# A change to a kernel

A Trainium2 kernel in raw Bass. Each change is traced through the code before it is run; then its result is given, and at the end why.

## The inputs

From the reference program:

~~~python
D_MODEL = 1024
BATCH = 1
SEQ = 256
DEPTH = 1
CONV_CH = D_MODEL // 2
CONV_K = 31
CONV_GROUPS = 8
POOL_CH = D_MODEL // 2
POOL_WINDOWS = (2, 4, 8, 16)
N_POOL_GROUPS = len(POOL_WINDOWS)
POOL_GROUP_CH = POOL_CH // N_POOL_GROUPS
POOL_GROUP_OUT = D_MODEL // N_POOL_GROUPS
N_BRANCH = 2
COL_A_VAL = CONV_CH
COL_A_GATE = 2 * CONV_CH
COL_POOL = 2 * CONV_CH + POOL_CH
COL_GATE_A = COL_POOL + D_MODEL
IN_COLS = COL_POOL + N_BRANCH * D_MODEL
D_FF = ((8 * D_MODEL // 3 + 127) // 128) * 128
FFN_K = 3
ALPHA = (2.0 * DEPTH) ** 0.25
BETA = (8.0 * DEPTH) ** -0.25
LN_EPS = 1e-5
N_MOD = 6
DEPTH_2 = 2
N_MIXERS = 3
GDN_DK = 128
GDN_DV = 128
GDN_HEADS = D_MODEL // GDN_DK
GDN_CONV = 4
GDN_CHUNK = 64
GDN_QK = GDN_HEADS * GDN_DK
GDN_V = GDN_HEADS * GDN_DV
GDN_IN = 2 * GDN_QK + 2 * GDN_V + 2 * GDN_HEADS
MOBA_DH = 128
MOBA_HEADS = D_MODEL // MOBA_DH
MOBA_BLOCK = 256
MOBA_TOPK = 3
MOBA_QBLOCK = 16
ROPE_THETA = 500000.0
ROPE_DIMS = MOBA_DH // 4
RET_DK = 256
def setup_inputs(seed=0):
    out = dict(first_inputs(seed))
    for name, value in second_inputs(seed + 1).items():
        if name != "x":
            out[name + "_2"] = value
    return out
def setup_inputs(seed=0):
    import zlib
    import numpy as np
    out = dict(_drawn_inputs(seed))
    spreads = {}
    factors = {'b_ada': 8.0,
     'b_dw_a': 8.0,
     'ln_a_g': 8.0,
     'ln_a_b': 49.013,
     'pool_scale': 8.0,
     'b_dw_f': 8.0,
     'a_norm_g_2': 22.712}
    for name, (base, spread) in spreads.items():
        noise = np.random.default_rng([zlib.crc32(name.encode()), seed]).standard_normal(out[name].shape)
        drawn = base * np.exp(spread * noise) if base else spread * noise
        out[name] = jnp.asarray(drawn.astype(out[name].dtype))
    for name, factor in factors.items():
        out[name] = (out[name] * factor).astype(out[name].dtype)
    return out
~~~

## The kernel

This version passes the check below. Parts that the changes do not touch are left out, as marked.

~~~python
from contextlib import ExitStack
import numpy as np
import concourse.bass as bass
from concourse import mybir
F = mybir.dt.float32
FR = mybir.dt.float32r
ALU = mybir.AluOpType
ACT = mybir.ActivationFunctionType
AX = mybir.AxisListType
P = 128
S = 256
D = 1024
NC = D // P
FF = 22
HEADS = 8
ALPHA1 = 2.0 ** 0.25
ALPHA2 = 4.0 ** 0.25
LN_EPS = 1e-5
NORM_EPS = 1e-6
RAW = 11
SPLIT = 5
NEG = -1e30
VEC = [("b_ada", 48), ("b_dw_a", 4), ("ln_a_g", 4), ("ln_a_b", 4), ("pool_scale", 8), ("ln1_g", 8),
# ... lines 24 to 26 left out
VOFF = {}
# ... lines 28 to 31 left out
NVEC = _n
CST = [("ident", 128), ("tri", 128), ("mstrict", 128), ("caus0", 128), ("caus", 128), ("lev", 7 * 128),
       ("levT1", 128), ("cos", 256), ("sin", 256), ("icnt", 64), ("sel", 240)]
COFF = {}
# ... lines 36 to 39 left out
NCST = _n
MODS = {"sh1": 0, "sc1": 8, "g1": 16, "sh2": 24, "sc2": 32, "g2": 40}
# ... lines 42 to 56 left out
    def swiglu(i):
        out = []
        for j in range(FF):
            out += [(f"w13{i}", j), (f"w13{i}", FF + j)]
            if j >= 2:
                out += [(f"w2{i}", j - 2)]
        return out + [(f"w2{i}", FF - 2), (f"w2{i}", FF - 1)]
# ... lines 64 to 73 left out
PLAN = stream_plan()
def program(nc, wts, vecs, csts, xT, crep, out):
    with ExitStack() as ctx:
        def sb(name, shape, dt=F):
            return ctx.enter_context(nc.sbuf_tensor(name, shape, dt))
        def sem(name):
            return ctx.enter_context(nc.semaphore(name))
# ... lines 81 to 95 left out
        B = [sb(f"B{i}", [P, NC, S]) for i in range(6)]
        st = sb("st", [P, 2, S])
        ev = sb("ev", [P, 4, S])
        fh = sb("fh", [P, 4, S], FR)
        fl = sb("fl", [P, 4, S], FR)
        Z = sb("Z", [P, 24 * 256])
        ypad = Z[:, 0:4 * 288].rearrange("p (g s) -> p g s", g=4)
        sm = sb("sm", [P, 256])
        bank = [ctx.enter_context(nc.psum_tensor(f"ps{i}", [P, 512], F)) for i in range(8)]
        def V(name, i=0, n=1):
            return vec[:, VOFF[name] + i:VOFF[name] + i + n]
        def C(name, a=0, b=None):
            n = dict(CST)[name]
            return cst[:, COFF[name] + a:COFF[name] + (n if b is None else b)]
        ident = C("ident")
        names = ["sync", "gpsimd", "scalar", "tensor", "vector"]
# ... lines 112 to 131 left out
        def pe(waits, make, sig=True):
            return put("tensor", waits, make, sig)
        def act(waits, o, i, f, sig=True, **kw):
            return put("scalar", waits, lambda g: g.activation(o, i, f, **kw), sig)
        def ve(waits, make):
            return put("vector", waits, make)
        def tt(waits, o, a, b, op, e="vector"):
            return put(e, waits, lambda g: g.tensor_tensor(o, a, b, op))
        def MM(o, l, r, start, stop):
            return lambda g: g.matmul(o, l, r, start=start, stop=stop, skip_group_check=True)
        def TR(o, i, idn):
            return lambda g: g.transpose(o, i, idn)
        def RC(o, i):
            return lambda g: g.reciprocal(o, i)
        def RD(o, i, ax, op):
            return lambda g: g.tensor_reduce(o, i, ax, op)
        def SH(o, i):
            return lambda g: g.stream_shuffle(o, i, [(p + 16) % 32 for p in range(32)])
        def ts(waits, o, a, s1, s2, op0, op1=None, e="vector"):
            if op1 is None:
                return put(e, waits, lambda g: g.tensor_scalar(o, a, s1, None, op0))
            return put(e, waits, lambda g: g.tensor_scalar(o, a, s1, s2, op0, op1))
        def stt(waits, o, a, s, b, op0, op1):
            return put("vector", waits, lambda g: g.scalar_tensor_tensor(out=o, in0=a, scalar=s, in1=b, op0=op0,
                                                                         op1=op1))
        def cp(waits, o, i, e="vector"):
            return put(e, waits, lambda g: g.tensor_copy(o, i))
        sent = [0]
# ... lines 160 to 163 left out
        def send(tok):
            i = sent[0]
            if i >= len(PLAN):
                return
            sent[0] += 1
            for t in [tok] if tok else []:
                s, v = t
                if passed["sync"].get(id(s), 0) < v:
                    passed["sync"][id(s)] = v
                    queue["sync"].append(lambda g, s=s, v=v: g.wait_ge(s, v))
            src = wts[i]
            queue["sync"].append(lambda g: g.dma_start(raw[:, i % RAW, :], src).then_inc(raws[i % RAW], 16))
        def landed(i):
            return (raws[i % RAW], 16 * (i // RAW + 1))
        released = {}
        def release(i, tok):
            released[i] = tok
            while sent[0] < len(PLAN) and sent[0] - RAW in released:
                send(released[sent[0] - RAW])
        late = []
        def run_late(force=False):
            while late and (force or late[0][0] + 2 <= len(used)):
                late.pop(0)[1]()
        modtok = {}
        def ada(i, n, r):
            name = ["sh1", "sc1", "g1", "sh2", "sc2", "g2"][MB_ORDER[n // 8]]
            mcol = mod[:, MODS[name] + n % 8:MODS[name] + n % 8 + 1]
            t = put("vector", [landed(i), cstok], lambda g: g.tensor_tensor_reduce(
                r, r, crow[:, :], 1.0, 0.0, ALU.mult, ALU.add, mcol))
            if n % 8 == 7:
                col = MODS[name]
                one = 1.0 if name[:2] == "sc" else 0.0
                modtok[name] = stt([t, t_vec], mod[:, col:col + 8], mod[:, col:col + 8], one, V("b_ada", col, 8),
                                   ALU.add, ALU.add)
            release(i, t)
        def feed_one():
# ... lines 200 to 209 left out
            nsplit[0] += 1
            free = used[j - SPLIT] if j >= SPLIT else None
            a = act([landed(i), free], hi[:, j % SPLIT, :], r, ACT.Copy)
            b = tt([a, landed(i), free], lo[:, j % SPLIT, :], r, hi[:, j % SPLIT, :].bitcast(F), ALU.subtract)
            ready.append(b)
            release(i, b)
            return True
        MB_ORDER = [1, 0, 2, 4, 3, 5]
        def feed():
            for _ in range(2):
                if nsplit[0] - len(used) >= SPLIT or fed[0] >= len(PLAN):
                    return
                while fed[0] < len(PLAN) and not feed_one():
                    pass
        def spin(n):
            for _ in range(n):
                pe([t_ones] + pfree[7], MM(bank[7][:, 0:S], idle[:, 0:P], idle[:, :], True, True), False)
        bg = []
        pfree = {b: [] for b in range(8)}
        def background(n):
            for _ in range(min(n, len(bg))):
                bg.pop(0)()
        order = [u for u in PLAN if u[0] != "ada"]
        def take(kind, n, ahead=0):
            run_late()
            j = len(used) + ahead
            assert order[j] == (kind, n), (order[j], kind, n)
            while nsplit[0] <= j:
                feed()
            return j, hi[:, j % SPLIT, :], lo[:, j % SPLIT, :], ready[j]
        def finish(tok):
            used.append(tok)
        def mm3(o, wh, wl, xh, xl, waits, first, last, sig, flip=False):
            for n, (a, b) in enumerate(((wh, xh), (wh, xl), (wl, xh))):
                l, r = (b, a) if flip else (a, b)
                t = pe(waits if n == 0 else [], MM(
                    o, l, r, start=(first and n == 0), stop=(last and n == 2)),
                    sig and n == 2)
            return t
        def nmaj(kind, n, o, xh, xl, xt, free):
            j, wh, wl, t = take(kind, n)
            for k in range(8):
                w = [t, xt[k]] + (free if k == 0 else [])
                last = mm3(o, wh[:, k * 128:k * 128 + 128], wl[:, k * 128:k * 128 + 128], xh[:, k, :], xl[:, k, :],
                           w, k == 0, k == 7, k == 7)
            finish(last)
            return last
        def acc(b0, n):
            return bank[(b0 + n // 2) % 8][:, (n % 2) * S:(n % 2) * S + S]
        def kmaj(kind, k, b0, xh, xl, xt, first, last, free):
            j, wh, wl, t = take(kind, k)
            toks = []
            for n in range(8):
                w = [t, xt] + (free if n == 0 else [])
                tok = mm3(acc(b0, n), wh[:, n * 128:n * 128 + 128], wl[:, n * 128:n * 128 + 128], xh, xl, w,
                          first and n % 2 == 0, last, n % 2 == 1)
                toks.append(tok)
            toks = [toks[n | 1] for n in range(8)]
            finish(toks[-1])
            return toks
# ... lines 270 to 285 left out
        def bc(a, n):
            return a.unsqueeze(1).to_broadcast([P, n, S])
        def stats_rstd(y, ytoks, nch, one, sq, yc, bm, bv, free):
# ... lines 289 to 294 left out
            for k in range(0, nch, 2):
                c = tt([m] + free, yc[:, k:k + 2, :], y[:, k:k + 2, :], bc(bank[bm][:, 0:S], 2), ALU.subtract)
                q = act([c], sq[:, k:k + 2, :], yc[:, k:k + 2, :], ACT.Square)
                ct += [c, c]
                qs.append(q)
            for k in range(0, nch, 2):
                if k in (0, nch - 2):
                    for kk in (k, k + 1):
                        v = pe([qs[k // 2]], MM(bank[bv][:, 0:S], ones[:, one, :], sq[:, kk, :], start=(kk == 0),
                                                stop=(kk == nch - 1)), kk == nch - 1)
                else:
                    q = tt([qs[k // 2]], sq[:, k, :], sq[:, k, :], sq[:, k + 1, :], ALU.add)
                    v = pe([q], MM(bank[bv][:, 0:S], ones[:, one, :], sq[:, k, :], start=False, stop=False), False)
            if used:
                feed()
            if used:
                spin(38)
            s = act([v], st[:, 0, :], bank[bv][:, 0:S], ACT.Sqrt, bias=eps[:, 0:1])
            r = ve([s], RC(st[:, 1, :], st[:, 0, :]))
            return ct, r, m, v
        def apply_norm(ct, r, nch, yc, gain, bias, o, gtoks=(), oh=None, ol=None, free=()):
            toks = []
            held = []
            def low(kk, v, b):
                toks.append(tt([v, b, *free], ol[:, kk, :], o[:, kk, :], oh[:, kk, :].bitcast(F), ALU.subtract))
            for k in range(0, nch, 2):
                a = tt([r, ct[k]], yc[:, k:k + 2, :], yc[:, k:k + 2, :], bc(st[:, 1, :], 2), ALU.mult)
                late_lows, held = held, []
                for kk in (k, k + 1):
# ... lines 324 to 328 left out
                    if oh is None and kk % 2:
                        v = act([a, *gtoks], o[:, kk, :], yc[:, kk, :], ACT.Identity, scale=gain(kk), bias=bias(kk))
                    else:
                        v = ts([a, *gtoks], o[:, kk, :], yc[:, kk, :], gain(kk), bias(kk), ALU.mult, ALU.add)
                    if oh is not None:
                        held.append((kk, v, b))
                    else:
                        toks.append(v)
            for x in held:
                low(*x)
            return toks
        def norm(y, ytoks, nch, one, sq, yc, bm, bv, free, gain, bias, o, gtoks=(), oh=None, ol=None):
            ct, r, m, v = stats_rstd(y, ytoks, nch, one, sq, yc, bm, bv, free)
            return apply_norm(ct, r, nch, yc, gain, bias, o, gtoks, oh, ol)
        def warm(f):
            act([t_ones], dummy[:, 0:1], ones[:, 2, 0:1], f)
        def split(src, toks, oh, ol, n=NC, free=()):
            out = []
            for k in range(n):
                a = act([toks[k], *free], oh[:, k, :], src[:, k, :], ACT.Copy)
                out.append(tt([a], ol[:, k, :], src[:, k, :], oh[:, k, :].bitcast(F), ALU.subtract))
            return out
        def modcol(name):
            return lambda k: mod[:, MODS[name] + k:MODS[name] + k + 1]
# ... lines 353 to 358 left out
        run_late(True)
        feed()
        ht = apply_norm(ct, r0, 8, B[1], modcol("sc1"), modcol("sh1"), h, [modtok["sc1"], modtok["sh1"]], hh, hl)
        xs = B[2]
        def scale_x(k, toks):
            return act([toks[k]], xs[:, k, :], xa[:, k, :], ACT.Copy, scale=ALPHA1)
        nb = [0]
        early = {}
        def start_tiles(units, banks):
            jobs = []
            for i, (kind, n) in enumerate(units):
                feed()
                b = banks[nb[0] % len(banks)]
                nb[0] += 1
                jobs.append((kind, n, b, take(kind, n, i)))
            for k in range(8):
                for kind, n, b, (j, wh, wl, t) in jobs:
                    w = [t, ht[k]] + (pfree[b] if k == 0 else [])
                    early[kind, n] = (b, mm3(bank[b][:, 0:S], wh[:, k * 128:k * 128 + 128], wl[:, k * 128:k * 128 + 128],
                                             hh[:, k, :], hl[:, k, :], w, k == 0, k == 7, k == 7))
            for kind, n, b, _ in jobs:
                finish(early[kind, n][1])
        def tile_out(kind, n, banks, x=None):
            if (kind, n) in early:
                feed()
                return early.pop((kind, n))
            b = banks[nb[0] % len(banks)]
            nb[0] += 1
            feed()
            t = nmaj(kind, n, bank[b][:, 0:S], hh, hl, ht, pfree[b])
            return b, t
# ... lines 390 to 404 left out
        def conv_tap(i):
            for t in range(4):
                w = V("w_dw_a", t * 31 + i)
                src = ya[:, t, 2 + i:2 + i + S]
                if i == 0:
                    cvt[t] = ts([yt[t], t_vec, pad], cv[:, t, :], src, w, V("b_dw_a", t), ALU.mult, ALU.add)
                else:
                    cvt[t] = stt([cvt[t]], cv[:, t, :], src, w, cv[:, t, :], ALU.mult, ALU.add)
        ndg = [0]
        dused = []
        dtok = {}
        def conv_build(i):
            for t in range(4):
                d = cv[:, 4 + (ndg[0] % 8) // 2, (ndg[0] % 2) * P:(ndg[0] % 2) * P + P]
                fr = [dused[ndg[0] - 8]] if ndg[0] >= 8 else [yt[3], t_cst, t_vec]
                ndg[0] += 1
                dtok[i, t] = d, act(fr, d, ident, ACT.Copy, scale=V("w_dw_a", t * 31 + i))
        def conv_diag(i):
            if i < 30:
                conv_build(i + 1)
            for t in range(4):
                d, a = dtok[i, t]
                dused.append(pe([a, yt[t]], MM(acc(0, t), d, ya[:, t, 2 + i:2 + i + S], i == 16 and t % 2 == 0,
                                               i == 30)))
        def conv_sum():
            for b in range(2):
                a = tt([dused[-1], *cvt], cv[:, 2 * b:2 * b + 2, :], cv[:, 2 * b:2 * b + 2, :],
                       bank[b][:, :].rearrange("p (a b) -> p a b", a=2), ALU.add)
            cvt[:] = [a] * 4
        for i in range(16):
            bg.append(lambda i=i: conv_tap(i))
            if i == 0:
                bg.append(lambda: conv_build(16))
            else:
                bg.append(lambda i=i: conv_diag(15 + i))
        bg.append(conv_sum)
        pu = B[1][:, :, :].rearrange("p c s -> p (c s)")
        up = pu[:, 0:4 * 272].rearrange("p (g s) -> p g s", g=4)
        pz = put("gpsimd", [ht[7]], lambda g: g.memset(up[:, :, 0:16], 0.0))
        ut = []
        for t in range(4):
            b, m = tile_out("in", 8 + t, R4)
            a = act([m, ht[7]], up[:, t, 16:272], bank[b][:, 0:S], ACT.Copy)
            pfree[b] = [a]
            ut.append(a)
            background(2)
        pa, pb_ = B[2], B[3]
        ws = [pa[:, 0:5, :].rearrange("p c s -> p (c s)")[:, 0:1088].rearrange("p (g s) -> p g s", g=4),
              pb_[:, 0:5, :].rearrange("p c s -> p (c s)")[:, 0:1088].rearrange("p (g s) -> p g s", g=4)]
        lv = []
        pst = []
        pooled = h
        ph, plo = fh, fl
        def window(lev):
            src, tk = lv[-1] if lv else (up, ut[3])
            sh = 1 << lev
            dst = ws[lev % 2]
            t1 = tt([tk, pz, ut[3]], dst[:, lev:4, sh:272], src[:, lev:4, sh:272], src[:, lev:4, 0:272 - sh], ALU.add)
            lv.append((dst, cp([tk, t1], dst[:, lev:4, 0:sh], src[:, lev:4, 0:sh])))
        def pool_group(g):
            sgrp = lv[g][0][:, g, 16:272]
            a = tt([lv[3][1], t_cst], pooled[:, g, 0:16], sgrp[:, 0:16], C("icnt", g * 16, g * 16 + 16), ALU.mult)
            b = stt([lv[3][1]], pooled[:, g, 16:S], sgrp[:, 16:S], 0.5 ** (g + 1), up[:, g, 32:272], ALU.mult, ALU.subtract)
            a = tt([a], pooled[:, g, 0:16], pooled[:, g, 0:16], up[:, g, 16:32], ALU.subtract)
            a = act([a, b], ph[:, g, :], pooled[:, g, :], ACT.Copy)
            pst.append(tt([a], plo[:, g, :], pooled[:, g, :], ph[:, g, :].bitcast(F), ALU.subtract))
        for i in range(8):
            bg.insert(2 * i, (lambda i=i: window(i)) if i < 4 else (lambda i=i: pool_group(i - 4)))
        ga = B[4]
        gat = []
        for n in range(8):
            b, m = tile_out("in", 12 + n, R4)
            a = act([m, ht[7]], ga[:, n, :], bank[b][:, 0:S], ACT.Sigmoid)
            pfree[b] = [a]
            gat.append(a)
            background(2)
        feed()
        assert len(pst) == 4
        j, wh, wl, wt = take("pool", 0)
        ybt = []
        yb = B[5]
        for n in range(8):
            b = R4[nb[0] % 4]
            nb[0] += 1
            m = mm3(bank[b][:, 0:S], wh[:, n * 128:n * 128 + 128], wl[:, n * 128:n * 128 + 128], ph[:, n // 2, :],
                    plo[:, n // 2, :], [wt, pst[n // 2], *pfree[b]], True, True, True)
            a = act([m, t_vec], yb[:, n, :], bank[b][:, 0:S], ACT.Copy, scale=V("pool_scale", n))
            pfree[b] = [a]
            ybt.append(a)
        finish(m)
        mg = B[1]
        for n in range(8):
            b, m = tile_out("in", 20 + n, R4)
            a = act([m, yt[n] if n < 4 else ybt[n - 4]], ev[:, n % 4, :], bank[b][:, 0:S], ACT.Sigmoid)
            pfree[b] = [a]
            ybt[n] = tt([a, ybt[n]], yb[:, n, :], yb[:, n, :], ev[:, n % 4, :], ALU.mult)
            background(2)
        background(99)
        yn = B[2]
        at = norm(cv, cvt, 4, 1, B[3], yn, 0, 1, [pst[3], lv[3][1]], lambda k: V("ln_a_g", k), lambda k: V("ln_a_b", k), yn)
        yh, yl = hh[:, 4:8, :], hl[:, 4:8, :]
        gates_done = used[-1]
        s4 = []
        for k in range(4):
            a = act([at[k]], cv[:, k, :], yn[:, k, :], ACT.Silu)
            b = cp([a, gates_done], yh[:, k, :], cv[:, k, :])
            s4.append(tt([b], yl[:, k, :], cv[:, k, :], yh[:, k, :].bitcast(F), ALU.subtract))
        for k in range(4):
            feed()
            toks = kmaj("pw", k, 2, yh[:, k, :], yl[:, k, :], s4[k], k == 0, k == 3,
                        [t for b in R4 for t in pfree[b]])
        mt = []
        for n in range(8):
            a = tt([toks[n], gat[n]], mg[:, n, :], acc(2, n), ga[:, n, :], ALU.mult)
            pfree[2 + n // 2] = [a]
            a = tt([a, ybt[n]], mg[:, n, :], mg[:, n, :], yb[:, n, :], ALU.add)
            a = act([a], hh[:, n, :], mg[:, n, :], ACT.Copy)
            if n:
                mt.append(tt([a0], hl[:, n - 1, :], mg[:, n - 1, :], hh[:, n - 1, :].bitcast(F), ALU.subtract))
            a0 = a
        mt.append(tt([a0], hl[:, 7, :], mg[:, 7, :], hh[:, 7, :].bitcast(F), ALU.subtract))
        xst = [scale_x(k, [t_x] * 8) for k in range(8)]
        for k in range(8):
            if k < 7:
                feed()
            toks = kmaj("out", k, 6, hh[:, k, :], hl[:, k, :], mt[k], k == 0, k == 7,
                        [t for b in (6, 7, 0, 1) for t in pfree[b]])
        def residual(toks, b0, gate, gtok, alpha):
            out = []
            warm(ACT.Sqrt)
            if gate is None:
                for n in range(0, 8, 2):
# ... lines 537 to 542 left out
            for n in range(8):
                t = stt([toks[n], gtok, xst[n]], xa[:, n, :], acc(b0, n), gate(n), xs[:, n, :], ALU.mult, ALU.add)
                out.append(t)
                pfree[(b0 + n // 2) % 8] = [t]
# ... lines 547 to 554 left out
        def scaled(k):
            xst[k] = scale_x(k, x1)
        for k in range(8):
            bg.append(lambda k=k: scaled(k))
        R3 = [4, 5, 6, 7]
        def ffn(kup, kdown, conv):
            ftoks = []
            ffree = []
            def down(j):
                if j < FF - 1:
                    feed()
                fr = [t for b in range(4) for t in pfree[b]] if j == 0 else []
                ts_ = kmaj(kdown, j, 0, fh[:, j % 4, :], fl[:, j % 4, :], ftoks[j], j == 0, j == FF - 1, fr)
                ffree.append(ts_[-1])
                return ts_
            evf = [None] * 4
            start_tiles([(kup, 0), (kup, FF), (kup, 1)], R3)
            for j in range(FF):
                got = []
                for half in (0, 1):
# ... lines 575 to 579 left out
                    if conv:
# ... lines 581 to 585 left out
                        if half == 1:
                            a = act([a], e, e, ACT.Gelu_apprx_tanh)
                    else:
                        a = act([m, evf[slot]], e, p0, ACT.Silu if half == 0 else ACT.Copy)
                        pfree[b] = [a]
                    got.append(a)
                s0, s1 = (2 * j) % 4, (2 * j + 1) % 4
                f = tt(got, ev[:, s0, :], ev[:, s0, :], ev[:, s1, :], ALU.mult)
                fr = [ffree[j - 4]] if j >= 4 else []
                a = act([f] + fr, fh[:, j % 4, :], ev[:, s0, :], ACT.Copy)
                z = tt([a], fl[:, j % 4, :], ev[:, s0, :], fh[:, j % 4, :].bitcast(F), ALU.subtract)
                evf[s0] = z
                evf[s1] = f
                ftoks.append(z)
                if j >= 2:
                    down(j - 2)
                background(1)
            down(FF - 2)
            return down(FF - 1)
# ... lines 605 to 612 left out
        def ba():
            for c in range(2):
                for k in range(8):
                    t = pe([x2[k], t_vec] + pfree[6], MM(
                        bank[6][:, c * 16:c * 16 + 16], xa[:, k, c * 128:c * 128 + 128], V("w_ba", k * 16, 16),
                        start=(c == 0 and k == 0), stop=(k == 7)), k == 7)
            return t
        pba = bank[6][:, 0:32].rearrange("p (c n) -> p c n", c=2)
        def smv(o, n=2):
            return sm[:, o:o + 8 * n].rearrange("p (c n) -> p c n", c=n)
# ... lines 623 to 628 left out
        def conv4(n, dst, b, m, toks):
            p0 = bank[b][:, 0:S]
            w = lambda i: V("a_conv", n * 4 + i)
            a = act([m, t_vec], dst, p0, ACT.Copy, scale=w(3))
            for i in (2, 1, 0):
                d = 3 - i
                a = stt([a, m], dst[:, d:], p0[:, 0:S - d], w(i), dst[:, d:], ALU.mult, ALU.add)
            pfree[b] = [a]
            soon.append(lambda: toks.append(act([a], dst, dst, ACT.Silu)))
            if len(soon) > 1:
                soon.pop(0)()
        def settle():
            while soon:
                soon.pop(0)()
        norms = {}
        def head_norms(dst, sqs, sqb, scale, bsum, bb, key, ready_of, apply):
            def squares(i):
                q = act(ready_of(2 * i) + ready_of(2 * i + 1) + sqs(i), sqb[:, 2 * i:2 * i + 2, :],
                        dst[:, 2 * i:2 * i + 2, :], ACT.Square)
                norms[key, "sq", i] = q
            def sums(i):
                for n in (2 * i, 2 * i + 1):
                    m = pe([norms[key, "sq", i], t_cst] + pfree[bsum], MM(
                        bank[bsum][:, 0:S], C("sel", 112 - 16 * n, 240 - 16 * n), sqb[:, n, :], start=(n == 0),
                        stop=(n == 7)), n % 2 == 1)
                norms[key, "m"] = m
            def root():
                a = act([norms[key, "m"], norms.get("st")], st[:, 0, :], bank[bsum][:, 0:S], ACT.Sqrt,
                        bias=eps[:, 1:2], scale=scale)
                pfree[bsum] = [a]
                norms["st"] = norms[key, "r"] = ve([a, norms.get("rd")], RC(st[:, 1, :], st[:, 0, :]))
            def spread(i):
                for n in (2 * i, 2 * i + 1):
                    m = pe([norms[key, "r"]] + pfree[bb[i % 2]], MM(
                        bank[bb[i % 2]][:, (n % 2) * S:(n % 2) * S + S], ident[:, 16 * n:16 * n + 1].to_broadcast([P, P]),
                        st[:, 1, :], start=(n % 2 == 0), stop=True))
                norms["rd"] = m
                pfree[bb[i % 2]] = [apply(i, m, bank[bb[i % 2]][:, :].rearrange("p (a b) -> p a b", a=2))]
            return ([lambda i=i: squares(i) for i in range(4)], [lambda i=i: sums(i) for i in range(4)], root,
                    [lambda i=i: spread(i) for i in range(4)])
        def l2(dst, toks, scale, sqb, banks, busy, key):
            def apply(i, m, v):
                d = dst[:, 2 * i:2 * i + 2, :]
                toks[2 * i] = toks[2 * i + 1] = stt([m], d, d, scale, v, ALU.mult, ALU.mult)
                return toks[2 * i]
            sq, sm_, root, spread = head_norms(dst, lambda i: busy(), sqb, 1.0, banks[0], banks[1:], key,
                                               lambda n: [toks[n]], apply)
            return sq[0:2] + [sm_[0], sq[2], sm_[1], sq[3], sm_[2], lambda: (sm_[3](), root())] + spread
        qt, kt = [], []
        RQ = [4, 5, 7, 0, 1, 2, 3]
# ... lines 679 to 697 left out
        gcol = smv(32)
        egc = smv(144)
        nbeg = smv(48)
        kdec = smv(160)
        G = {}
        def gates():
            for c in range(2):
                m = pe([gt, t_cst] + pfree[6], MM(
                    bank[6][:, c * 8:c * 8 + 8], C("tri"), gg[:, c, :], start=(c == 0), stop=True))
            G["gc"] = cp([m], gcol, bank[6][:, 0:16].rearrange("p (c n) -> p c n", c=2))
            pfree[6] = [G["gc"]]
        qdec = Z[:, 2048:3072].rearrange("p (n s) -> p n s", n=8)
        def rows(c, q):
            bk = [3, 6][q]
            for i in range(4):
                hd = 4 * q + i
                m = pe([gt, t_cst] + pfree[bk], MM(
                    bank[bk][:, i * P:i * P + P], gg[:, c, hd:hd + 1].to_broadcast([P, P]), C("tri"),
                    start=(i == 0), stop=True), i == 3)
            for i in range(4):
                hd = 4 * q + i
                a = act([m, G["gc"]], gr[:, c, hd, :], bank[bk][:, i * P:i * P + P], ACT.Identity, scale=-1.0,
                        bias=gcol[:, c, hd:hd + 1])
            if c == 0:
                a = act([a], kdec[:, 0, 4 * q:4 * q + 4], gr[:, c, 4 * q:4 * q + 4, P - 1], ACT.Copy, scale=-1.0)
            else:
                qv = qdec[:, 4 * q:4 * q + 4, :].rearrange("p a b -> p (a b)")
                a = act([m], qv, bank[bk][:, :], ACT.Copy)
            pfree[bk] = [a]
            v = gr[:, c, 4 * q:4 * q + 4, :]
            G["x", c, q] = tt([a, t_cst], v, v, C("caus").unsqueeze(1).to_broadcast([P, 4, P]), ALU.min)
        def decays():
            a = act([G["gc"]], egc, gcol, ACT.Exp)
            G["nbeg"] = stt([a, bt], nbeg, egc, -1.0, beta, ALU.mult, ALU.mult)
            G["kdec"] = act([G["x", 0, 1]], kdec[:, 0, :], kdec[:, 0, :], ACT.Exp)
            for c in range(2):
                for q in range(2):
                    v = gr[:, c, 4 * q:4 * q + 4, :]
                    G["D", c, q] = act([G["x", c, q]], v, v, ACT.Exp)
            for q in range(2):
                v = qdec[:, 4 * q:4 * q + 4, :]
                e = act([G["x", 1, q]], v, v, ACT.Exp)
                G["qd", q] = tt([e, qt[4 * q + 3]], v, v, qb[:, 4 * q:4 * q + 4, P:2 * P], ALU.mult)
        lq = l2(qb, qt, 128.0 ** -0.5, B[0], [0, 1, 2], lambda: [], "q")
        rw = [lambda c=c, q=q: rows(c, q) for c in range(2) for q in range(2)]
        bg.extend([settle, lq[0], gates, lq[1], rw[0], lq[2], lq[3], rw[1], lq[4], lq[5], rw[2], lq[6], rw[3]] + lq[7:])
        for n in range(8):
            b, m = tile_out("gdn", 8 + n, R2)
            conv4(8 + n, kb[:, n, :], b, m, kt)
            background(2)
        bg.append(decays)
        bg.extend(l2(kb, kt, 1.0, B[0], [3, 1, 2], lambda: [norms["q", "m"]], "k"))
        bg.insert(0, settle)
        lt = Z[:, 3072:5120].rearrange("p (g i s) -> p g i s", g=4, i=4)
        tm = B[0][:, :, :].rearrange("p a b -> p (a b)").rearrange("p (g i s) -> p g i s", g=4, i=4)
        tT = B[1][:, :, :].rearrange("p a b -> p (a b)").rearrange("p (g i s) -> p g i s", g=4, i=4)
        aT = Z[:, 0:2048].rearrange("p (g i s) -> p g i s", g=4, i=4)
        pm = ev[:, :, :].rearrange("p a b -> p (a b)").rearrange("p (g i s) -> p g i s", g=2, i=4)
        T = {}
        npm = [0]
        BK = [0, 1, 2, 3, 6]
        nbk = [0]
        def nextbank():
            b = BK[nbk[0] % 5]
            nbk[0] += 1
            return b
        def ga_(c, q):
            g_ = 2 * c + q
            b1 = nextbank()
            sl = slice(c * P, c * P + P)
            for i in range(4):
                hd = 4 * q + i
                m = pe([kt[hd]] + pfree[b1], MM(
                    bank[b1][:, i * P:i * P + P], kb[:, hd, sl], kb[:, hd, sl], start=(i == 0), stop=True), i == 3)
            b2 = nextbank()
            for i in range(4):
                hd = 4 * q + i
                m2 = pe([kt[hd], qt[hd]] + pfree[b2], MM(
                    bank[b2][:, i * P:i * P + P], qb[:, hd, sl], kb[:, hd, sl], start=(i == 0), stop=True), i == 3)
            x = pm[:, npm[0] % 2]
            w = T.get(("pm", npm[0] % 2))
            for i in range(4):
                hd = 4 * q + i
                a = stt([m, G["D", c, q], bt, w], x[:, i, :], bank[b1][:, i * P:i * P + P],
                        beta[:, c, hd:hd + 1], gr[:, c, hd, :], ALU.mult, ALU.mult)
            pfree[b1] = [a]
            a = tt([a], x, x, C("mstrict").unsqueeze(1).to_broadcast([P, 4, P]), ALU.mult)
            y = tm[:, g_]
            a2 = tt([a, m2], aT[:, g_], bank[b2][:, :].rearrange("p (i s) -> p i s", i=4), gr[:, c, 4 * q:4 * q + 4, :],
                    ALU.mult)
            pfree[b2] = [a2]
            b3 = nextbank()
            for i in range(4):
                m3 = pe([a, t_cst] + pfree[b3], TR(bank[b3][:, i * P:i * P + P], x[:, i, :], ident),
                        i == 3)
            l = cp([m3], lt[:, g_], bank[b3][:, :].rearrange("p (i s) -> p i s", i=4))
            pfree[b3] = [l]
            b4 = nextbank()
            for i in range(4):
                m4 = pe([a2, t_cst] + pfree[b4], TR(bank[b4][:, i * P:i * P + P], aT[:, g_, i, :],
                                                                           ident), i == 3)
            T["aT", g_] = act([m4], aT[:, g_], bank[b4][:, :].rearrange("p (i s) -> p i s", i=4), ACT.Copy)
            pfree[b4] = [T["aT", g_]]
            idb = ident.unsqueeze(1).to_broadcast([P, 4, P])
            a = tt([a], tm[:, g_], x, C("lev", 0, P).unsqueeze(1).to_broadcast([P, 4, P]), ALU.mult)
            T["T", g_] = tt([a], tm[:, g_], idb, tm[:, g_], ALU.subtract)
            a = tt([l], tT[:, g_], lt[:, g_], C("levT1").unsqueeze(1).to_broadcast([P, 4, P]), ALU.mult)
            T["TT", g_] = tt([a], tT[:, g_], idb, tT[:, g_], ALU.subtract)
            T["L", g_] = l
            T["pm", npm[0] % 2] = T["TT", g_]
            npm[0] += 1
        def level_p(lv_, g_):
            b1 = nextbank()
            for i in range(4):
                m = pe([T["L", g_], T["T", g_]] + pfree[b1], MM(bank[b1][:, i * P:i * P + P], lt[:, g_, i, :],
                                                               tm[:, g_, i, :], start=(i == 0), stop=True), i == 3)
            key = T["slot", g_] = ("pm", npm[0] % 2)
            npm[0] += 1
            a = tt([m, T.get(key), t_cst], pm[:, key[1]], bank[b1][:, :].rearrange("p (i s) -> p i s", i=4),
                   C("lev", lv_ * P, lv_ * P + P).unsqueeze(1).to_broadcast([P, 4, P]), ALU.mult)
            pfree[b1] = [a]
            T["P", g_] = a
        def level_t(lv_, g_):
            a, key = T["P", g_], T["slot", g_]
            x = pm[:, key[1]]
            b3 = nextbank()
            for i in range(4):
                m3 = pe([a, T["TT", g_]] + pfree[b3], MM(bank[b3][:, i * P:i * P + P], x[:, i, :], tT[:, g_, i, :],
                                                        start=(i == 0), stop=True), i == 3)
            m2 = m3
            if lv_ < 6:
                b2 = nextbank()
                for i in range(4):
                    m2 = pe([a, T["TT", g_]] + pfree[b2], MM(bank[b2][:, i * P:i * P + P], tT[:, g_, i, :], x[:, i, :],
                                                            start=(i == 0), stop=True), i == 3)
                T["T", g_] = tt([m2], tm[:, g_], tm[:, g_], bank[b2][:, :].rearrange("p (i s) -> p i s", i=4),
                                ALU.subtract)
                pfree[b2] = [T["T", g_]]
            T[key] = m2
            T["TT", g_] = tt([m3, m2], tT[:, g_], tT[:, g_], bank[b3][:, :].rearrange("p (i s) -> p i s", i=4),
                             ALU.subtract)
            pfree[b3] = [T["TT", g_]]
        rv = h[:, :, :].rearrange("p a b -> p (a b)").rearrange("p (g i s) -> p g i s", g=4, i=4)
        kd = Z[:, 5120:6144].rearrange("p (g i s) -> p g i s", g=2, i=4)
        vt = []
        def tokmaj_v(c, q):
            b1 = nextbank()
            for i in range(4):
                m = pe([vt[4 * q + i], t_cst] + pfree[b1], TR(
                    bank[b1][:, i * P:i * P + P], vb[:, 4 * q + i, c * P:c * P + P], ident), i == 3)
            for i in range(4):
                hd = 4 * q + i
                a = act([m, bt], rv[:, 2 * c + q, i, :], bank[b1][:, i * P:i * P + P], ACT.Copy,
                        scale=beta[:, c, hd:hd + 1])
            pfree[b1] = [a]
            T["rv", 2 * c + q] = a
        def tokmaj_k(q):
            b1 = nextbank()
            for i in range(4):
                m = pe([kt[4 * q + i], t_cst] + pfree[b1], TR(
                    bank[b1][:, i * P:i * P + P], kb[:, 4 * q + i, 0:P], ident), i == 3)
            for i in range(4):
                hd = 4 * q + i
                a = act([m, G["kdec"]], kd[:, q, i, :], bank[b1][:, i * P:i * P + P], ACT.Copy,
                        scale=kdec[:, 0, hd:hd + 1])
            pfree[b1] = [a]
            T["kd", q] = a
        for n in range(8):
            b, m = tile_out("gdn", 16 + n, R2)
            conv4(16 + n, vb[:, n, :], b, m, vt)
            background(3)
        background(99)
        settle()
        for g_ in range(4):
            bg.append(lambda g_=g_: ga_(g_ // 2, g_ % 2))
        for q in range(2):
            bg.append(lambda q=q: tokmaj_k(q))
        for g_ in range(4):
            bg.append(lambda g_=g_: tokmaj_v(g_ // 2, g_ % 2))
        vn = vb[:, :, :].rearrange("p a b -> p (a b)").rearrange("p (g i s) -> p g i s", g=4, i=4)
        ss = lt
        def solve(g_):
            b1 = nextbank()
            for i in range(4):
                m = pe([T["TT", g_], T["rv", g_], T.get(("r1", g_ - 2))] + pfree[b1], MM(
                    bank[b1][:, i * P:i * P + P], tT[:, g_, i, :], rv[:, g_, i, :], start=(i == 0), stop=True), i == 3)
            a = cp([m, T["rv", 3]], vn[:, g_], bank[b1][:, :].rearrange("p (i s) -> p i s", i=4))
            pfree[b1] = [a]
            T["vn", g_] = a
        def state(q):
            b2 = nextbank()
            for i in range(4):
                m = pe([T["kd", q], T["vn", q]] + pfree[b2], MM(
                    bank[b2][:, i * P:i * P + P], kd[:, q, i, :], vn[:, q, i, :], start=(i == 0), stop=True), i == 3)
            T["S", q] = act([m, T["TT", 0], T["TT", 1]], ss[:, q], bank[b2][:, :].rearrange("p (i s) -> p i s", i=4),
                            ACT.Copy)
            pfree[b2] = [T["S", q]]
        def carry(q):
            b3 = nextbank()
            for i in range(4):
                m = pe([T["S", q], kt[7]] + pfree[b3], MM(
                    bank[b3][:, i * P:i * P + P], kb[:, 4 * q + i, P:2 * P], ss[:, q, i, :], start=(i == 0), stop=True), i == 3)
            T["ks", q] = m
            for i in range(4):
                hd = 4 * q + i
                a = stt([m, T["rv", 2 + q], G["nbeg"]], rv[:, 2 + q, i, :], bank[b3][:, i * P:i * P + P],
                        nbeg[:, 1, hd:hd + 1], rv[:, 2 + q, i, :], ALU.mult, ALU.add)
            pfree[b3] = [a]
            T["r1", q] = a
        steps = sorted([(lv_, g_) for lv_ in range(1, 7) for g_ in range(4)], key=lambda u: (u[0] + 2 * (u[1] // 2), u[1]))
        between = {21: solve, 22: state, 23: carry}
        for n, u in enumerate(steps):
            bg.append(lambda u=u: level_p(*u))
            if n:
                bg.append(lambda u=steps[n - 1]: level_t(*u))
            if n in between:
                for q in range(2):
                    bg.append(lambda f=between[n], q=q: f(q))
        bg.append(lambda: level_t(*steps[-1]))
        zt = []
        for n in range(8):
            b, m = tile_out("gdn", 24 + n, R2)
            a = act([m], zb[:, n, :], bank[b][:, 0:S], ACT.Silu)
            pfree[b] = [a]
            zt.append(a)
            background(6)
        background(99)
        warm(ACT.Sqrt)
        ob = kb
        for q in range(2):
            solve(2 + q)
        oh, ol = hh, hl
        for q in range(2):
            b1 = nextbank()
            for i in range(4):
                m = pe([T["vn", q], T["aT", q]] + pfree[b1], MM(
                    bank[b1][:, i * P:i * P + P], vn[:, q, i, :], aT[:, q, i, :], start=(i == 0), stop=True), i == 3)
            o0 = ob[:, 4 * q:4 * q + 4, 0:P]
            t0 = cp([m, T["ks", 0], T["ks", 1], T["kd", 0], T["kd", 1]], o0,
                    bank[b1][:, :].rearrange("p (i s) -> p i s", i=4))
            pfree[b1] = [t0]
            b2 = nextbank()
            for i in range(4):
                pe([T["S", q], G["qd", q]] + pfree[b2], MM(
                    bank[b2][:, i * P:i * P + P], ss[:, q, i, :], qdec[:, 4 * q + i, :], start=(i == 0), stop=False), False)
            for i in range(4):
                m = pe([T["vn", 2 + q], T["aT", 2 + q]], MM(
                    bank[b2][:, i * P:i * P + P], vn[:, 2 + q, i, :], aT[:, 2 + q, i, :], start=False, stop=True), i == 3)
            o1 = ob[:, 4 * q:4 * q + 4, P:2 * P]
            t1 = act([m, T["ks", 0], T["ks", 1]], o1, bank[b2][:, :].rearrange("p (i s) -> p i s", i=4), ACT.Copy)
            pfree[b2] = [t1]
            T["o", q] = (t0, t1)
        sq = qb
        rt_ = [None] * 4
        def gated(i, m, v):
            ov = ob[:, 2 * i:2 * i + 2, :]
            a = stt([m, t_vec], ov, ov, V("a_norm_g"), v, ALU.mult, ALU.mult)
            rt_[i] = tt([a, zt[2 * i + 1]], ov, ov, zb[:, 2 * i:2 * i + 2, :], ALU.mult)
            return a
# ... lines 957 to 963 left out
        def oparts(i):
            hs = [act([rt_[i]], oh[:, k, :], ob[:, k, :], ACT.Copy) for k in (2 * i, 2 * i + 1)]
            for k in (2 * i, 2 * i + 1):
                otk.append(tt([hs[k % 2]], ol[:, k, :], ob[:, k, :], oh[:, k, :].bitcast(F), ALU.subtract))
        for i in range(4):
            ospread[i]()
# ... lines 970 to 972 left out
        for k in range(8):
            if k < 7:
                feed()
            toks = kmaj("gout", k, 0, oh[:, k, :], ol[:, k, :], otk[k], k == 0, k == 7,
                        [t for b in range(4) for t in pfree[b]])
        def post(toks, g, b, i, parts=(hh, hl)):
            rt = residual(toks, 0, None, None, ALPHA2)
            x = norm(xa, rt, 8, 0, B[0], B[1], 4, 5, pfree[4] + pfree[5], lambda k: V(g, 8 * i + k),
                     lambda k: V(b, 8 * i + k), xa, (), *parts)
            pfree[4], pfree[5] = [x[0]], [x[0]]
            return x
# ... lines 984 to 990 left out
        def rope(dst, toks, n):
            x = dst[0:32, n:n + 2, :]
            y = sw[0:32, n:n + 2, :]
            two = [32, 2, S]
            a = ve([toks[n], toks[n + 1]], SH(y, x))
            b = tt([a, t_cst], y, y, C("sin")[0:32, :].unsqueeze(1).to_broadcast(two), ALU.mult)
            c = tt([b], x, x, C("cos")[0:32, :].unsqueeze(1).to_broadcast(two), ALU.mult)
            toks[n] = toks[n + 1] = tt([c], x, x, y, ALU.add)
# ... lines 999 to 1001 left out
        for n in range(8):
            b, m = tile_out("qkv", n, R2)
            a = act([m], qq[:, n, :], bank[b][:, 0:S], ACT.Copy)
            pfree[b] = [a]
            qt.append(a)
            if n % 2:
                bg.append(lambda n=n: rope(qq, qt, n - 1))
            if n:
                background(1)
        for n in range(8):
            b, m = tile_out("qkv", 8 + n, R2)
            a = act([m], kk_[:, n, :], bank[b][:, 0:S], ACT.Copy)
            pfree[b] = [a]
            kt.append(a)
            if n % 2:
                bg.append(lambda n=n: rope(kk_, kt, n - 1))
            background(1)
        background(99)
        SC = 128.0 ** -0.5
        pr = B[0][:, :, :].rearrange("p a b -> p (a b)").rearrange("p (h s) -> p h s", h=8)
# ... lines 1022 to 1024 left out
        ABK = [4, 5, 6, 7]
        na = [0]
        def abank():
            b = ABK[na[0] % 4]
            na[0] += 1
            return b
# ... lines 1031 to 1044 left out
        def exps(hd):
            a = prt["s", hd]
            s = stat[:, hd, :]
            e0 = act([a], p0[:, hd, :], p0[:, hd, :], ACT.Exp, bias=s[:, 0:1], scale=SC, accum_out=s[:, 2:3])
            e1 = act([a], pr[:, hd, :], pr[:, hd, :], ACT.Exp, bias=s[:, 1:2], scale=SC, accum_out=s[:, 3:4])
            prt["e", hd] = (e0, e1)
        def weights(hd):
            e0, e1 = prt["e", hd]
            s = stat[:, hd, :]
            r = ve([e0, e1], RC(s[:, 4:6], s[:, 2:4]))
            a = ts([r, e0], p0[:, hd, :], p0[:, hd, :], s[:, 4:5], None, ALU.mult)
            c = ts([r, e1], pr[:, hd, :], pr[:, hd, :], s[:, 5:6], None, ALU.mult)
            prt[hd] = (a, c)
        warm(ACT.Exp)
        for k in range(8):
            feed()
            j, wh, wl, wt = take("vt", k)
            for c in range(2):
                for n in range(2):
                    b = 2 * c + n
                    m = mm3(bank[b][:, :], wh[:, n * 512:n * 512 + 512], wl[:, n * 512:n * 512 + 512],
                            hh[:, k, c * P:c * P + P], hl[:, k, c * P:c * P + P],
                            [wt, ht[k]] + (pfree[b] if k == 0 else []), k == 0, k == 7, True, flip=True)
            finish(m)
            if k:
# ... lines 1070 to 1076 left out
        for b in (0, 2, 1, 3):
            w = vv[:, b // 2, (b % 2) * 512:(b % 2) * 512 + 512]
            a = act([m], w, bank[b][:, :], ACT.Copy) if b < 2 else cp([m], w, bank[b][:, :])
            pfree[b] = [a]
            vtk.append(a)
        weights(6)
        weights(7)
        def turned(hd):
            a, c = prt[hd]
            b = abank()
            pe([a, c, t_cst] + pfree[b], TR(bank[b][:, 0:P], p0[:, hd, :], ident), False)
            pe([], TR(bank[b][:, P:2 * P], pr[:, hd, 0:P], ident), False)
            t = pe([], TR(bank[b][:, 2 * P:3 * P], pr[:, hd, P:2 * P], ident))
            d = act([t, kt[7], prt.get(("m", hd - 4))], pT3[:, hd % 4, :], bank[b][:, 0:3 * P], ACT.Copy)
            pfree[b] = [d]
            prt["d", hd] = d
        otk = [None] * 8
        def apply(hd):
            b2 = abank()
            vh = lambda c: vv[:, c, hd * P:hd * P + P]
            pe([prt["d", hd], *vtk] + pfree[b2], MM(
                bank[b2][:, 0:S], vh(0), pT3[:, hd % 4, 0:S], start=True, stop=False), False)
            m = pe([], MM(bank[b2][:, P:S], vh(1), pT3[:, hd % 4, 2 * P:3 * P], start=False, stop=True))
            prt["m", hd] = m
            a = act([m], hh[:, hd, :], bank[b2][:, 0:S], ACT.Copy)
            otk[hd] = tt([a], hl[:, hd, :], bank[b2][:, 0:S], hh[:, hd, :].bitcast(F), ALU.subtract)
            pfree[b2] = [otk[hd]]
        turned(0)
# ... lines 1105 to 1108 left out
        for k in range(8):
            if k < 7:
                feed()
            toks = kmaj("bout", k, 0, hh[:, k, :], hl[:, k, :], otk[k], k == 0, k == 7,
                        [t for b in range(4) for t in pfree[b]])
# ... lines 1114 to 1122 left out
        for c in range(2):
            for q in range(2):
                b = 2 * c + q
                for i in range(4):
                    k = 4 * q + i
                    m = pe([x6[k]] + pfree[b], TR(
                        bank[b][:, i * P:i * P + P], xa[:, k, c * P:c * P + P], ident), i == 3)
                a = (act([m], ofin[:, c, q * 512:q * 512 + 512], bank[b][:, :], ACT.Copy) if q else
                     cp([m], ofin[:, c, q * 512:q * 512 + 512], bank[b][:, :]))
                if q == 0:
                    aw = a
# ... lines 1134 to 1140 left out
        def _(g):
            for f in queue["sync"]:
                f(g)
        @block.gpsimd
        def _(g):
            for f in queue["gpsimd"]:
                f(g)
        @block.scalar
        def _(g):
            for f in queue["scalar"]:
                f(g)
        @block.tensor
        def _(g):
            for f in queue["tensor"]:
                f(g)
        @block.vector
        def _(g):
            for f in queue["vector"]:
                f(g)
ADA = [1, 0, 2, 4, 3, 5]
# ... lines 1161 to 1184 left out
def _cols(a):
    return np.asarray(a).reshape(-1, P).T
# ... lines 1187 to 1201 left out
def _nmaj(w):
    return w.reshape(8, P, -1, P).transpose(2, 1, 0, 3).reshape(-1, P, 1024)
# ... lines 1204 to 1218 left out
def kernel(**inputs):
# ... lines 1220 to 1230 left out
    aps = {k: nc.dram_tensor(k, a.shape, F, kind="ExternalInput").ap() for k, a in arrays.items()}
    out = nc.dram_tensor("out", (1, S, D), F, kind="ExternalOutput").ap()
# ... lines 1233 to 1236 left out
~~~

## The check

Each version is built for the chip and then run in the instruction-level simulator with its race detector on. The run must end, and the outputs must be finite and agree with the reference within bounds. A version can fail by a data race, a semaphore race, a deadlock, NaN or inf, wrong values, a read of memory that it has not written, or a refusal by the build. The simulator fills memory that was never written with NaN and refuses most reads of bytes that still belong to an earlier tile.

## Change 1, to the kernel above

~~~diff
--- before.py
+++ after.py
@@ -461,15 +461,23 @@
             dst = ws[lev % 2]
             t1 = tt([tk, pz, ut[3]], dst[:, lev:4, sh:272], src[:, lev:4, sh:272], src[:, lev:4, 0:272 - sh], ALU.add)
             lv.append((dst, cp([tk, t1], dst[:, lev:4, 0:sh], src[:, lev:4, 0:sh])))
+        gtok = []
         def pool_group(g):
+            if g:
+                p = act(gtok[g - 1], ph[:, g - 1, :], pooled[:, g - 1, :], ACT.Copy)
+            if g < 4:
+                pool_mean(g)
+            if g:
+                pst.append(tt([p], plo[:, g - 1, :], pooled[:, g - 1, :], ph[:, g - 1, :].bitcast(F), ALU.subtract))
+        def pool_mean(g):
             sgrp = lv[g][0][:, g, 16:272]
             a = tt([lv[3][1], t_cst], pooled[:, g, 0:16], sgrp[:, 0:16], C("icnt", g * 16, g * 16 + 16), ALU.mult)
             b = stt([lv[3][1]], pooled[:, g, 16:S], sgrp[:, 16:S], 0.5 ** (g + 1), up[:, g, 32:272], ALU.mult, ALU.subtract)
             a = tt([a], pooled[:, g, 0:16], pooled[:, g, 0:16], up[:, g, 16:32], ALU.subtract)
-            a = act([a, b], ph[:, g, :], pooled[:, g, :], ACT.Copy)
-            pst.append(tt([a], plo[:, g, :], pooled[:, g, :], ph[:, g, :].bitcast(F), ALU.subtract))
+            gtok.append([a, b])
         for i in range(8):
             bg.insert(2 * i, (lambda i=i: window(i)) if i < 4 else (lambda i=i: pool_group(i - 4)))
+        bg.insert(15, lambda: pool_group(4))
         ga = B[4]
         gat = []
         for n in range(8):
@@ -501,6 +509,7 @@
             background(2)
         background(99)
         yn = B[2]
+        warm(ACT.Sqrt)
         at = norm(cv, cvt, 4, 1, B[3], yn, 0, 1, [pst[3], lv[3][1]], lambda k: V("ln_a_g", k), lambda k: V("ln_a_b", k), yn)
         yh, yl = hh[:, 4:8, :], hl[:, 4:8, :]
         gates_done = used[-1]
@@ -727,6 +736,7 @@
             v = gr[:, c, 4 * q:4 * q + 4, :]
             G["x", c, q] = tt([a, t_cst], v, v, C("caus").unsqueeze(1).to_broadcast([P, 4, P]), ALU.min)
         def decays():
+            feed()
             a = act([G["gc"]], egc, gcol, ACT.Exp)
             G["nbeg"] = stt([a, bt], nbeg, egc, -1.0, beta, ALU.mult, ALU.mult)
             G["kdec"] = act([G["x", 0, 1]], kdec[:, 0, :], kdec[:, 0, :], ACT.Exp)
@@ -790,7 +800,7 @@
             for i in range(4):
                 m3 = pe([a, t_cst] + pfree[b3], TR(bank[b3][:, i * P:i * P + P], x[:, i, :], ident),
                         i == 3)
-            l = cp([m3], lt[:, g_], bank[b3][:, :].rearrange("p (i s) -> p i s", i=4))
+            l = act([m3], lt[:, g_], bank[b3][:, :].rearrange("p (i s) -> p i s", i=4), ACT.Copy)
             pfree[b3] = [l]
             b4 = nextbank()
             for i in range(4):
@@ -868,12 +878,9 @@
             background(3)
         background(99)
         settle()
-        for g_ in range(4):
-            bg.append(lambda g_=g_: ga_(g_ // 2, g_ % 2))
         for q in range(2):
+            bg.append(lambda q=q: ga_(0, q))
             bg.append(lambda q=q: tokmaj_k(q))
-        for g_ in range(4):
-            bg.append(lambda g_=g_: tokmaj_v(g_ // 2, g_ % 2))
         vn = vb[:, :, :].rearrange("p a b -> p (a b)").rearrange("p (g i s) -> p g i s", g=4, i=4)
         ss = lt
         def solve(g_):
@@ -910,6 +917,10 @@
             bg.append(lambda u=u: level_p(*u))
             if n:
                 bg.append(lambda u=steps[n - 1]: level_t(*u))
+            if n in (1, 3):
+                bg.append(lambda q=n // 2: ga_(1, q))
+            if n in (4, 6, 8, 10):
+                bg.append(lambda g_=n // 2 - 2: tokmaj_v(g_ // 2, g_ % 2))
             if n in between:
                 for q in range(2):
                     bg.append(lambda f=between[n], q=q: f(q))
@@ -920,7 +931,7 @@
             a = act([m], zb[:, n, :], bank[b][:, 0:S], ACT.Silu)
             pfree[b] = [a]
             zt.append(a)
-            background(6)
+            background([2, 2, 4, 4, 6, 6, 6, 6][n])
         background(99)
         warm(ACT.Sqrt)
         ob = kb
~~~

### Trace

1. Hunks in order.
 - Pool: the high split `ph` and low split `plo` of group g-1 are now issued around `pool_mean(g)`. A list `gtok` is added, and `bg.insert(15, ...)` adds a ninth job.
 - `warm(ACT.Sqrt)` is added before `norm(cv, ...)`. It writes `dummy`.
 - `feed()` is added at the head of `decays`. It touches hi/lo slots and raws.
 - In `ga_`, the copy from bank b3 to `lt[:, g_]` moves from vector to scalar.
 - The initial `bg` list becomes ga_(0,0), tokmaj_k(0), ga_(0,1), tokmaj_k(1).
 - In the steps loop, `ga_(1, n // 2)` is appended at n = 1 and 3, and `tokmaj_v` at n = 4, 6, 8, 10. Both use the rotating banks BK, and `ga_` also uses the two `pm` slots counted by `npm`.
 - `background(6)` becomes a table of counts.

2. Pool split. Does `assert len(pst) == 4` still hold? The inserts put windows at 0, 2, 4, 6, groups 0..3 at 8, 10, 12, 14, and pool_group(4) at 15. Eight tiles with `background(2)` pop 16 jobs, indices 0 to 15, so the last one popped is pool_group(4). For g = 0 only the mean is issued. For g = 1..4 `pst` gains one entry, four in all.
 Ordering: `act(gtok[g - 1], ph...)` waits on both a and b, the writers of columns 0:16 and 16:S. The subtract waits on p, and p waits on a and b. The pool matmuls wait on `pst[n // 2]`, which covers ph through p. Closed.

3. `warm(ACT.Sqrt)` is one more scalar write to `dummy[:, 0:1]`, in a form used elsewhere. No printed line reads `dummy`. Nothing here changes data.

4. `feed()` in `decays`. Can it split a slot that is still in use? `feed` returns when `nsplit[0] - len(used) >= SPLIT`, and a split waits on `used[j - SPLIT]`. Jobs are popped after `tile_out` has called `finish`, so there is no half-taken weight. The deciding part of `feed_one` is partly left out, but the printed waits cover hi and lo.

5. `l` on scalar. ScalarE may read PSUM and write SBUF, and `lt` is fp32. The vector op that forms tT waits on `l`. Matmuls on `lt` wait on `T["L", g_]`, which is that same token. `pfree[b3] = [l]` keeps the bank. The `pm` slot is released by `T["TT", g_]`, which waits on l, and l waits on the transposes m3. Closed.

6. Does `ga_(1, q)` come before the first use of groups 2 and 3? Sorting by (lv + 2*(g//2), g) gives s0=(1,0), s1=(1,1), s2=(2,0), s3=(2,1), s4=(3,0), s5=(3,1), s6=(1,2), s7=(1,3), and so on to s23=(6,3). ga_(1,0) and ga_(1,1) are appended at n = 1 and 3, before n = 6. `tokmaj_v` finishes with group 3 at n = 10, before `solve` at n = 21, which reads `T["rv", 3]`. The keys exist in time. Where `gr` lives is left out, so its overlap with `kd` is not judged.

7. The two `pm` slots. `ga_` takes `npm[0] % 2` and raises npm once. `level_p` also takes a slot, but the slot stays in use until the matching `level_t`, which is issued one level_p later. By hand:
 - ga_(0,0): slot 0, npm 1. ga_(0,1): slot 1, npm 2; `T["pm",1]` = TT of group 1.
 - level_p(s0): slot 0, npm 3.
 - level_p(s1): slot 1, npm 4; `T["slot",1]` = ("pm",1).
 - level_t(s0): reads slot 0, sets `T["pm",0]` = its m2.
 - ga_(1,0): npm is 4, slot 0, waits w = that m2. This is safe. npm 5.
 - level_p(s2): npm is 5, so slot 1, npm 6.
 - level_t(s1): reads `x = pm[:, key[1]]` with key ("pm",1), slot 1.
 Slot 1 holds P of s1 and has not been read when level_p(s2) claims it. Without the inserted ga_, s2 would take slot 0, already given back by level_t(s0). The single increment flips the parity.

8. Does a wait nevertheless order the two? The write is `tt([m, T.get(key), t_cst], pm[:, 1], ...)` on vector. Here m is s2's own matmul, and `T.get(("pm",1))` is still the TT token of ga_(0,1), since `T[key] = m2` for s1 is set only when level_t(s1) is built. So the write does not wait for level_t(s1). Its matmuls also stand after s2's in the tensor queue, so m says nothing about them.
 In the other direction, the reads are matmuls waiting on `[a, T["TT", g_]] + pfree[b]`, with a = `T["P",1]` from level_p(s1) and TT of group 1. Both come earlier on vector than the new write.

9. Could the bank tokens supply the order? Count `nbk`: ga_(0,0) 0-3, tokmaj_k(0) 4, ga_(0,1) 5-8, tokmaj_k(1) 9, p(s0) 10, p(s1) 11, t(s0) 12-13, ga_(1,0) 14-17, p(s2) 18, t(s1) 19-20. Bank index 19 % 5 = 4 was last used at 14 and 20 % 5 = 0 at 15; their releases are the vector tokens a and a2 of ga_(1,0), both before s2's write. So t(s1) does not wait on s2's write either. The PE read of `pm[:, 1]` and the VectorE write of it are unordered both ways. The Trainium skill's overview says engines run in parallel and synchronize only through semaphores, so queue positions on two engines give nothing. The body of `put` is left out; the printed lines pass explicit waits everywhere, and none names this pair.

10. Does it repeat? p(s3) takes slot 0 (npm 7), t(s2) reads slot 1, ga_(1,1) takes slot 1 after t(s2)'s m2 (npm 8), then p(s4) takes slot 0 while t(s3) has not read slot 0. This is the same collision again. After that, alternation resumes with each slot returned in time. If vector wins, the matmuls of group 1 use group 0's product, so values would also be wrong.

11. The background counts sum to 36 pops before `background(99)` drains the rest, so every job still runs. List order fixes the slot collision whatever the counts.

12. Weighing. Steps 2, 4 and 5 close on named waits. Step 8 is a missing order on any schedule, which a race detector reports before outputs are compared. Wrong values are a possible consequence and rank below. No cyclic wait was seen. The forecast is a data race on slot 1 of `pm`, between the VectorE write in level_p(2,0) and the TensorE reads in level_t(1,1).

Verdict before the run: it fails with a data race (chance of passing: 4 in 100).

### Result

The version failed with a data race.

~~~text
RaceCondition: Single-core race (core 0)
WRITE(ev) without proper synchronization with prior op READ(ev) which is PE instruction #3719, but this WRITE is only synchronized with PE instructions through #3714.
Prior Instruction I-6615 :  PE Matmult out=[dt.float32@ps0_set:[[512, 128], [1, 128]]] in=[dt.float32@ev_set+512:[[1024, 128], [1, 128]], dt.float32@B1_set+512:[[2048, 128], [1, 128]]] start_tensor_calc=True stop_tensor_calc=True tile_size=(128, 128) tile_position=(0, 0) 
Current Instruction I-13469 : DVE TensorTensor wait:S[d_tensor]>=365 out=[dt.float32@ev_set+512:[[1024, 128], [1, 512]]] in=[dt.float32@ps3_set:[[512, 128], [1, 512]], dt.float32@cst_set+896:[[2480, 128], [0, 4], [1, 128]]] op=AluOpType.mult  update:S[d_vector]++1
~~~

## Trying a fix

Steps 7 to 9 found this fault: `ev_set+512` is `pm` slot 1, `ps3` is bank index 18 of level_p(2,0), `ps0` is index 20, the second product of level_t(1,1) (#3719). The repair leaves `npm`'s parity unchanged by `ga_(1, q)`; this serves step 10's repeat as well.

~~~diff
--- before.py
+++ after.py
@@ -816,5 +816,5 @@
             T["L", g_] = l
             T["pm", npm[0] % 2] = T["TT", g_]
-            npm[0] += 1
+            npm[0] += 1 - c
         def level_p(lv_, g_):
             b1 = nextbank()
~~~

Both `ga_(1, q)` calls borrow slot 0, just returned by level_t, and leave it current. The next level_p takes slot 0 and waits for the `T["TT", g_]` token, which follows every read of the borrowed slot. The pending P stays alone in slot 1. Bank order is unchanged. The remaining risk is the left-out placement of `gr`: if it overlapped `kd`, the earlier `tokmaj_k` would spoil group 2 or 3. An alias with `aT`, in the same layout, would be harmless. Chance of passing: 86 in 100.

The patched version passed the check.

The run passed, so the simulator finds neither collision; the patched version was not run on a chip. The patch cures the fault: `1 - c` leaves the count alone in both `ga_(1, q)` calls, and the next `level_p` claims a slot whose token covers its readers. No part of the change is given up. Appending both calls before the steps loop would also do, but loses their interleaving. The worry about `gr` and `kd` rested on left-out lines; the pass shows no harm in the simulator. No run tested the other hunks alone.

## Why change 1 failed

The deciding rule is that a pending `level_p` keeps its `pm` slot until the matching `level_t`, built one `level_p` later, so consecutive `level_p` calls must alternate slots. In the passing kernel all four `ga_` calls preceded the steps, which protected that alternation. The need for a named wait comes from the message and the overview page: engines run in parallel and are ordered only by semaphores. A chip is exposed to the same overwrite (not run).

The trace in hindsight. Steps 7 and 8 decided it: the slot count by hand, then the missing wait. Recounted, the slots, npm values, `nextbank` indices and the 36 pops agree with the code. The message confirms step 9's banks for indices 18 and 20. The second collision in step 10, `level_p(3,0)` (s4) over the slot 0 that still holds s3 = (2,1), was not reached by the failing run. The patched version lacks it, since `ga_(1,1)` leaves the count as it found it and s4 takes the slot that this call used. Its pass settles, for the simulator, the doubts of steps 4 and 6, which leaned on left-out parts of `feed_one` and on where `gr` lives.

To carry over. When a job that draws from a rotating slot counter is moved between software-pipelined jobs drawing from the same counter, recount the slots and check that the next claimant's stored token already names the last reader.
